# Transformer block: adaptive norm, S5, sliding and compressed attention, feed-forward

A Trainium2 kernel in Tile, and a series of changes to it. Each change is traced through the code, then its result is given.

The kernel computes one transformer block over 1024 tokens, with most matmuls in float32r on a high and a low part of each operand. A first part projects the normalised input, runs the S5 scan and builds the key and value pages. The attention phase is then planned: 16 `a` units and 32 `c` units each contribute small steps with a plan time, and `run_plan()` traces them sorted by that time. Scores go through the two PSUM tiles in `pairs`, short results through three banks that `tbank()` hands out, the value sum through `sg[3]`, and SBUF pages come from slot pools such as `b` with 41 slots and `s` with 6. Tracked reads and writes of each tile order the engines, and a 32-step feed-forward loop adds its result into `x2` and stores it.

## The kernel

This version passes the check below. Parts that the changes do not touch are left out, as marked.

~~~python
import math
from contextlib import ExitStack
import concourse.bass as bass
import concourse.tile as tile
from concourse import mybir
from concourse._compat import with_exitstack
F32 = mybir.dt.float32
F32R = mybir.dt.float32r
I32 = mybir.dt.int32
AF = mybir.ActivationFunctionType
ALU = mybir.AluOpType
AX = mybir.AxisListType
PSUM = bass.MemoryType.PSUM
S = 1024
D = 1024
DFF = 4096
NT = 8
KD = 8
NF = DFF // 128
NEG = -1e30
EPS = 1e-6
GELU_C = math.sqrt(2.0 / math.pi)
RND = 12582912.0
MAGIC = 0x5F3759DF - (3 << 23) - (1 << 31)
WGROUPS = (("su", 256), ("aq", 384), ("akv", 256), ("cq", 402), ("cmp", 256), ("ck", 256), ("cv", 256))
SLOTS = dict(k=(1088, 4), b=(1040, 41), r=(804, 2), s=(384, 6))
SMALL = 1240
TC = dict(schedule_with_timeline_sim=True)
LAG = 2
A_DUR, A_LEAD, A_GAP = 5.5, 6.0, 2.0
C_PART, C_FIX, C_LEAD, C_GAP, C_TAIL = 1.0, 0.5, 1.0, 2.0, 3.0
def r32(ap):
    return ap.bitcast(F32R)
@with_exitstack
def trunk(ctx: ExitStack, tc: tile.TileContext, I, out):
    nc = tc.nc
    V, G, A, PE = nc.vector, nc.gpsimd, nc.scalar, nc.tensor
    sb = ctx.enter_context(tc.tile_pool(name="sb", bufs=1))
    pp = ctx.enter_context(tc.tile_pool(name="pp", bufs=1, space=PSUM))
    dr = ctx.enter_context(tc.tile_pool(name="dr", bufs=1, space=bass.MemoryType.DRAM))
    made = [0]
    def page(n, tag="b"):
        assert n <= SLOTS[tag][0]
        made[0] += 1
        return sb.tile([128, n], F32, name=f"{tag}{made[0]}", tag=tag, bufs=SLOTS[tag][1])
    pairs = [pp.tile([128, 1024], F32, name=f"pp{i}") for i in range(2)]
    sg = [pp.tile([128, 512], F32, name=f"ps{i}") for i in range(4)]
    sAB = [p[:, 0:512] for p in pairs]
    small = sb.tile([128, SMALL], F32, name="small")
    small_at = [0]
    def cols(n):
        a = small_at[0]
        small_at[0] += n
        assert small_at[0] <= SMALL
        return small[:, a:a + n]
    def split_lo(eng, lo, src, hi):
        eng.tensor_tensor(out=r32(lo), in0=src, in1=hi, op=ALU.subtract)
    def copy_hi(hi, src, scale=1.0):
        A.activation(out=r32(hi), in_=src, func=AF.Copy, scale=scale)
    def ts(o, a, s, op, s2=None, op2=None, eng=V):
        if op2 is None:
            eng.tensor_scalar(out=o, in0=a, scalar1=s, scalar2=None, op0=op)
        else:
            eng.tensor_scalar(out=o, in0=a, scalar1=s, scalar2=s2, op0=op, op1=op2)
    def tt(o, a, b, op, eng=V):
        eng.tensor_tensor(out=o, in0=a, in1=b, op=op)
    def stt(o, a, s, b, op, op2, eng=V):
        eng.scalar_tensor_tensor(out=o, in0=a, scalar=s, in1=b, op0=op, op1=op2)
    def mm3(o, lh, ll, rh, rl, start, stop):
        PE.matmul(out=o, lhsT=r32(lh), rhs=r32(rh), start=start, stop=False)
        PE.matmul(out=o, lhsT=r32(lh), rhs=r32(rl), start=False, stop=False)
        PE.matmul(out=o, lhsT=r32(ll), rhs=r32(rh), start=False, stop=stop)
    def gelu2(dst, x, w):
        A.activation(out=w, in_=x, func=AF.Square)
        ts(w, w, 0.044715, ALU.mult, 1.0, ALU.add)
        tt(w, w, x, ALU.mult)
        A.activation(out=w, in_=w, func=AF.Tanh, scale=GELU_C)
        if dst is not None:
            stt(dst, w, 1.0, x, ALU.add, ALU.mult)
    c8, c8u, vec = page(128, "s")[0:8], page(128, "s")[0:8], page(128, "s")[0:110]
    X = [page(1024) for _ in range(NT)]
    slab_of = {}
    def load_slab(j):
        slab_of[j] = [page(1024), page(1024)]
        for v in range(2):
            nc.sync.dma_start(out=slab_of[j][v], in_=I["ada1"][j, v])
    def load_x(i):
        nc.sync.dma_start(out=X[i], in_=I["x"][0, i * 128:i * 128 + 128, :])
# ... lines 89 to 95 left out
    wide = sb.tile([128, 240], F32, name="wide")
# ... lines 97 to 100 left out
    ones = sb.tile([128, 128], F32, name="ones")
    G.memset(ones, 1.0)
    mhalf = cols(1)
    G.memset(mhalf, -0.5)
    def rstd_pool(dst, ss, n, width):
        ts(dst, ss, 1.0 / width, ALU.mult, EPS, ALU.add, eng=G)
        tt(dst, dst, mhalf.to_broadcast([128, n]), ALU.pow, eng=G)
    def rstd_newton(y, ss, t, width):
        ts(ss, ss, 1.0 / width, ALU.mult, EPS, ALU.add)
        ts(y.bitcast(I32), ss.bitcast(I32), 1, ALU.logical_shift_right)
        ts(y.bitcast(I32), y.bitcast(I32), -1, ALU.mult, MAGIC, ALU.add)
        for f in (64.0, 16.0, 4.0):
            tt(t, y, y, ALU.mult)
            stt(t, t, f, ss, ALU.mult, ALU.mult)
            stt(y, t, -3.0, y, ALU.add, ALU.mult)
# ... lines 116 to 119 left out
    A.activation(out=cT, in_=sg[2][:, 0:8], func=AF.Copy, scale=0.5)
    PE.transpose(sg[2][:, 128:238], vec, ident[0:110, 0:110])
    VT = cols(110)
    V.tensor_copy(out=VT, in_=sg[2][:, 128:238])
    n1g = VT[:, 0:8]
    bsc1 = cols(8)
    ts(bsc1, VT[:, 24:32], 1.0, ALU.add)
    gqA, gqC = cols(1), cols(1)
    ts(gqA, VT[:, 72:73], 0.125, ALU.mult)
    ts(gqC, VT[:, 74:75], 0.125, ALU.mult)
    wada = I["w_ada"][0]
    wg_at = {}
    at = 0
    for name, n in WGROUPS:
        wg_at[name] = (at, n)
        at += D * n
    hTh = [page(1024) for _ in range(KD)]
    hTl = [page(1024) for _ in range(KD)]
    def load_w(name, kk):
# ... lines 139 to 143 left out
        if 2 * m <= 1024:
            u = page(2 * m)
            hi, lo = u[:, 0:m], u[:, m:2 * m]
        else:
            hi, lo = page(m), page(m)
        copy_hi(hi, raw)
        split_lo(V, lo, raw, hi)
        return [(hi[:, e * n:e * n + n], lo[:, e * n:e * n + n]) for e in range(2)]
    ss1, rs1 = cols(8), cols(8)
    for i in range(NT):
        A.activation(out=page(1024, "k"), in_=X[i], func=AF.Square, accum_out=ss1[:, i:i + 1])
        if i % 2 == 1:
            rstd_pool(rs1[:, i - 1:i + 1], ss1[:, i - 1:i + 1], 2, D)
            for t in range(i - 1, i + 1):
                ts(X[t], X[t], rs1[:, t:t + 1], ALU.mult, 1.0, ALU.mult)
    s1, sh1 = cols(8), cols(8)
    for j in range(KD):
        if j not in slab_of:
# ... lines 162 to 164 left out
        wh, wl = wpair[j % 2]
        s0, w = slab_of[j]
        a = page(128, "s")
        ts(a, s0[:, 0:128], cT[:, 0:1], ALU.mult, 1.0, ALU.mult)
        for k in range(1, KD):
            stt(a, s0[:, k * 128:k * 128 + 128], cT[:, k:k + 1], a, ALU.mult, ALU.add)
        w3 = w.rearrange("p (k c) -> p k c", k=KD)
        tt(w3, w3, cT.rearrange("p (k o) -> p k o", o=1).to_broadcast([128, KD, 128]), ALU.mult, G)
        for m in (512, 256, 128):
            tt(w[:, 0:m], w[:, 0:m], w[:, m:2 * m], ALU.add, G)
        for v, a_, dst in ((0, a, s1), (1, w[:, 0:128], sh1)):
            pc = sg[2][:, 256 + 16 * v + j:257 + 16 * v + j]
            PE.matmul(out=pc, lhsT=a_, rhs=ones[:, 0:1], start=True, stop=True)
            if v == 0:
                ts(dst[:, j:j + 1], pc, bsc1[:, j:j + 1], ALU.add, n1g[:, j:j + 1], ALU.mult)
            else:
                ts(dst[:, j:j + 1], pc, VT[:, 16 + j:17 + j], ALU.add)
        hf = page(1024, "k")
        for half in range(2):
            b = sg[half]
            for i in range(4):
                PE.transpose(b[:, i * 128:i * 128 + 128], X[half * 4 + i][:, j * 128:j * 128 + 128], ident)
            A.activation(out=hf[:, half * 512:half * 512 + 512], in_=b, func=AF.Identity,
                         scale=s1[:, j:j + 1], bias=sh1[:, j:j + 1])
        V.tensor_copy(out=r32(hTh[j]), in_=hf)
        split_lo(V, hTl[j], hf, hTh[j])
        for t in range(NT):
            o = pairs[t // 4][:, (t % 4) * 256:(t % 4) * 256 + 256]
            mm3(o, hTh[j][:, t::8], hTl[j][:, t::8], wh, wl, j == 0 and t % 2 == 0, j == KD - 1 and t % 2 == 1)
    s5c, wgb = page(896), page(1024)
    dB, bgB = s5c[:, 0:256], s5c[:, 256:512]
    wgh, wgl = wgb[:, 0:512], wgb[:, 512:1024]
    CTr, CTn = s5c[:, 512:640], s5c[:, 640:768]
    Pf = s5c[:, 768:896].rearrange("q (i ri gp) -> q i ri gp", i=8, ri=2)
    prow = page(128, "s")[0:24]
    nc.sync.dma_start(out=prow, in_=I["s5r"])
    BB = page(512)
    Bv = BB.rearrange("q (w ri gp p) -> q w ri gp p", w=2, ri=2, gp=8)
    crow = page(256, "s")
    wgr = page(512, "r")
    nc.sync.dma_start(out=crow, in_=I["s5c"])
    nc.sync.dma_start(out=BB[:, 0:256], in_=I["s5b"])
# ... lines 207 to 209 left out
    split_lo(G, wgl, wgr, wgh)
    PE.transpose(sg[3][:, 0:24], prow, ident[0:24, 0:24])
    PE.transpose(sg[3][:, 128:256], crow[:, 0:128], ident)
    PE.transpose(sg[3][:, 256:384], crow[:, 128:256], ident)
    prm = cols(24)
    V.tensor_copy(out=prm, in_=sg[3][:, 0:24])
    V.tensor_copy(out=CTr, in_=sg[3][:, 128:256])
    ts(CTn, sg[3][:, 256:384], -1.0, ALU.mult)
    def exp_full(o, a, k, r, bits):
        ts(r, a, -88.0, ALU.max, 88.7, ALU.min)
        ts(k, r, 1.4426950408889634, ALU.mult, RND, ALU.add)
        ts(k, k, RND, ALU.subtract)
# ... lines 222 to 230 left out
        tt(o, o, k, ALU.mult)
    e1, e2, e3 = cols(8), cols(8), cols(8)
    step, lre, lim, ph, mag, xr = cols(8), cols(8), prm[:, 8:16], cols(8), cols(8), cols(8)
    exp_full(step, prm[:, 16:24], e1, e2, e3)
    ts(lre, prm[:, 0:8], -1e-4, ALU.min)
# ... lines 236 to 242 left out
    stt(ph, e1, -3.0199159819567e-07, ph, ALU.mult, ALU.add)
    ts(ph, ph, 3.1415925, ALU.min, -3.1415925, ALU.max)
    sn, cs = cols(8), cols(8)
    A.activation(out=sn, in_=ph, func=AF.Sin)
    A.activation(out=cs, in_=ph, func=AF.Sin, scale=0.5)
    tt(cs, cs, cs, ALU.mult)
    ts(cs, cs, -2.0, ALU.mult, 1.0, ALU.add)
    Pr = cols(144).rearrange("q (r ri gp) -> q r ri gp", r=9, ri=2)
    cw1, cw2 = cols(64), cols(64)
    def cmul(eng, o, a, b, w1, w2):
        m = a.shape[1]
        v1 = w1[:, 0:m * 16].rearrange("q (m ri gp) -> q m ri gp", m=m, ri=2)
        v2 = w2[:, 0:m * 16].rearrange("q (m ri gp) -> q m ri gp", m=m, ri=2)
        bc = lambda x: x.rearrange("q (m ri gp) -> q m ri gp", m=1, ri=1).to_broadcast([128, m, 2, 8])
        tt(v1, a, bc(b[:, 0, :]), ALU.mult, eng)
        tt(v2, a, bc(b[:, 1, :]), ALU.mult, eng)
        tt(o[:, :, 0, :], v1[:, :, 0, :], v2[:, :, 1, :], ALU.subtract, eng)
        tt(o[:, :, 1, :], v1[:, :, 1, :], v2[:, :, 0, :], ALU.add, eng)
# ... lines 261 to 291 left out
    AB = [page(1024), page(1024)]
    ABv = [x.rearrange("q (gp c) -> q gp c", gp=8) for x in AB]
    w4 = lambda b: b.rearrange("q (gp r p) -> q gp r p", gp=8, r=8)
    def outer(eng, o, w, pa, xa, pb, xb, op):
        pw = lambda x: x.rearrange("q r (gp o) -> q gp r o", o=1).to_broadcast([128, 8, 8, 16])
        xw = lambda x: x.rearrange("q gp (o p) -> q gp o p", o=1).to_broadcast([128, 8, 8, 16])
        tt(w4(o), pw(pa), xw(xa), ALU.mult, eng)
        tt(w4(w), pw(pb), xw(xb), ALU.mult, eng)
        tt(o, o, w, op, eng)
# ... lines 301 to 303 left out
    aq_d = dr.tile([S, 384], F32, name="aq_d")
    cq_d = dr.tile([S, 384], F32, name="cq_d")
    mixB_d = dr.tile([128, 4096], F32, name="mixB_d")
# ... lines 307 to 315 left out
    def heads(x, n):
        return x.rearrange("p (h d) -> p h d", h=n)
    def head_ss(dst, ps, n):
        s = page(384, "s")[:, 0:n * 64]
        A.activation(out=s, in_=ps, func=AF.Square)
        V.tensor_reduce(out=dst, in_=heads(s, n), axis=AX.X, op=ALU.add)
    def load_group(name):
        return [c for kk in range(KD // 2) for c in load_w(name, kk)]
    def project(w, n, evac):
        for t in range(NT):
            o = sg[t % 2][:, 0:n]
            for k in range(KD):
                mm3(o, hTh[k][:, t * 128:t * 128 + 128], hTl[k][:, t * 128:t * 128 + 128],
                    w[k][0], w[k][1], k == 0, k == KD - 1)
            evac(t, o)
    def evac_q(dram, r, gate=False):
        def f(t, o):
            s = page(384, "s")
            A.activation(out=s, in_=o[:, 0:384], func=AF.Copy)
            nc.sync.dma_start(out=dram[t * 128:t * 128 + 128, :], in_=s)
            head_ss(r[:, t * 6:t * 6 + 6], o[:, 0:384], 6)
            if gate:
                A.activation(out=gat[:, t], in_=o[:, 384:402], func=AF.Tanh, scale=0.5)
        return f
    def kstack(src, gain, dst):
        for half in range(2):
            b = sg[2 + half]
            for i in range(4):
                PE.transpose(b[:, i * 128:i * 128 + 128], src(half * 4 + i), ident)
            for kv in range(2):
                pr = slice(kv * 64, kv * 64 + 64)
                po = slice(64 - kv * 64, 128 - kv * 64)
                d = dst(kv)[:, half * 512:half * 512 + 512]
                A.activation(out=r32(d[pr]), in_=b[pr], func=AF.Identity, scale=gain[pr])
                stt(r32(d[po]), b[pr], gain[pr], d[pr], ALU.mult, ALU.subtract)
    def vstack(dst, src):
        sv = src.rearrange("p (kv d) -> p kv d", kv=2)
        dv = dst.rearrange("p (kv x d) -> p kv x d", kv=2, x=2)
        for kv in range(2):
            A.activation(out=r32(dv[:, kv, kv]), in_=sv[:, kv], func=AF.Copy)
            tt(r32(dv[:, kv, 1 - kv]), sv[:, kv], dv[:, kv, kv], ALU.subtract)
    def knorm(raw, r, n):
        tt(raw, raw, r.rearrange("p (t h o) -> p t h o", t=8, o=1).to_broadcast([128, 8, n, 64]), ALU.mult)
    def newton_in_place(r, n):
        V.tensor_copy(out=tq2[:, 0:n], in_=r)
        rstd_newton(r, tq2[:, 0:n], tq1[:, 0:n], 64)
# ... lines 362 to 376 left out
    def group_aq(w):
        project(w, 384, evac_q(aq_d, rqA))
        newton_in_place(rqA, 48)
    def group_akv(w):
        VA = [page(1024) for _ in range(2)]
        kraw = page(1024)
        krv = kraw.rearrange("p (t c) -> p t c", t=8)
        def evac(t, o):
            A.activation(out=krv[:, t], in_=o[:, 0:128], func=AF.Copy)
            head_ss(rkA[:, t * 2:t * 2 + 2], o[:, 0:128], 2)
            vstack(VA[t // 4][:, t % 4 * 256:t % 4 * 256 + 256], o[:, 128:256])
# ... lines 388 to 390 left out
        KA = [page(1024) for _ in range(2)]
        kstack(lambda t: krv[:, t], VT[:, 73:74], lambda kv: KA[kv])
        return KA, VA
    def group_cq(w):
        project(w, 402, evac_q(cq_d, rqC, True))
        newton_in_place(rqC, 48)
        ts(gates, gates, 0.5, ALU.mult, 0.5, ALU.add)
        g0 = gat.rearrange("p t (h b) -> p t h b", b=3)[:, 0, :, 0]
        ts(g0, g0, rowok, ALU.mult)
    def raw_pair():
        r = [page(1024) for _ in range(2)]
        return r, lambda t: r[t // 4][:, t % 4 * 256:t % 4 * 256 + 256]
    def group_cmp(w):
        both, raw = raw_pair()
        project(w, 256, lambda t, o: A.activation(out=raw(t), in_=o, func=AF.Copy))
        T2 = [page(1040) for _ in range(2)]
        for i in range(2):
            to_t2(lambda t: raw(t)[:, i * 128:i * 128 + 128], T2[i])
        return T2
    def group_ck(w):
        both, raw = raw_pair()
        def evac(t, o):
            A.activation(out=raw(t), in_=o, func=AF.Copy)
            head_ss(rkC[:, t * 4:t * 4 + 4], o, 4)
# ... lines 415 to 423 left out
    def group_cv(w):
        VC = [[page(1024) for _ in range(2)] for _ in range(2)]
        def evac(t, o):
            for br in range(2):
                vstack(VC[br][t // 4][:, t % 4 * 256:t % 4 * 256 + 256], o[:, br * 128:br * 128 + 128])
        project(w, 256, evac)
        return VC
    def s5_main():
# ... lines 432 to 437 left out
        W = [[page(1024) for _ in range(2)] for _ in range(2)]
# ... lines 439 to 441 left out
        Y = [page(1024) for _ in range(2)]
# ... lines 443 to 498 left out
    def s5_readout_table():
        CA = [page(1024), page(1024)]
        wc = page(1024)
        cv3 = lambda x: x.rearrange("q (gp p) -> q gp p", gp=8)
        pf = lambda ri: Pf[:, :, ri, :]
        outer(G, CA[0], wc, pf(0), cv3(CTr), pf(1), cv3(CTn), ALU.add)
        outer(G, CA[1], wc, pf(0), cv3(CTn), pf(1), cv3(CTr), ALU.subtract)
        return CA
    def s5_rotation_table():
# ... lines 508 to 511 left out
        T = [page(1024), page(1024)]
# ... lines 513 to 536 left out
        MG = page(1024)
# ... lines 538 to 541 left out
    def s5_carry(Sj, T, MG):
# ... lines 543 to 566 left out
        H = []
# ... lines 568 to 573 left out
    def s5_readout(Y, CA, H):
        BD = [[page(1024) for _ in range(2)] for _ in range(2)]
# ... lines 576 to 657 left out
    def compress(i, T2):
# ... lines 659 to 693 left out
        if i == 0:
# ... lines 695 to 700 left out
            for kv in range(2):
                d, e = Ksel[kv][:, 0:64], Kwin[kv][:, 1024:1088]
                s = kt[:, kv * 64:kv * 64 + 64]
                A.activation(out=r32(d[0:64]), in_=s, func=AF.Identity, scale=gc)
                stt(r32(d[64:128]), s, gc, d[0:64], ALU.mult, ALU.subtract)
                A.activation(out=r32(e[0:64]), in_=s, func=AF.Identity, scale=gc)
                V.tensor_copy(out=r32(e[64:128]), in_=d[64:128])
        else:
            for kv in range(2):
                s = kc[kv * 64:kv * 64 + 64]
                if kv == 1:
                    V.tensor_copy(out=hy[0:64, 64:128], in_=s)
                    s = hy[0:64, 64:128]
                dh = Vcmp[kv][0:64, kv * 64:kv * 64 + 64]
                dl = Vcmp[kv][0:64, 64 - kv * 64:128 - kv * 64]
                A.activation(out=r32(dh), in_=s, func=AF.Copy)
                tt(r32(dl), s, dh, ALU.subtract)
    mod_d = dr.tile([4, 1024], F32, name="mod_d")
    def ada2(v):
        a = page(1024)
        for k in range(KD):
            sl = page(1024)
            nc.sync.dma_start(out=sl, in_=wada[k * 128:k * 128 + 128, v * D:v * D + D])
            if k == 0:
                ts(a, sl, cT[:, 0:1], ALU.mult, 1.0, ALU.mult, eng=G)
            else:
                ts(sl, sl, cT[:, k:k + 1], ALU.mult, 1.0, ALU.mult, eng=G)
                tt(a, a, sl, ALU.add, G)
        r = page(1024)[0:1]
        nc.sync.dma_start(out=r, in_=I["rowv"][:, 1158 + (v - 2) * D:1158 + (v - 1) * D])
        for h in range(2):
            c = slice(h * 512, h * 512 + 512)
            PE.matmul(out=sg[3][0:1], lhsT=ones[:, 0:1], rhs=a[:, c], start=True, stop=True)
            tt(r[:, c], sg[3][0:1], r[:, c], ALU.add)
        if v == 4:
            g = page(1024)[0:1]
            nc.sync.dma_start(out=g, in_=I["rowv"][:, 5254:6278])
            stt(r, r, 1.0, g, ALU.add, ALU.mult)
        nc.sync.dma_start(out=mod_d[v - 2:v - 1, :], in_=r)
    def mod_row(dst, v):
        nc.sync.dma_start(out=dst, in_=mod_d[v - 2:v - 1, :].to_broadcast([128, 1024]))
    T, MG = s5_rotation_table()
# ... lines 743 to 746 left out
    H = s5_carry(Sj, T, MG)
    CA = s5_readout_table()
    KA, VA = group_akv(w)
# ... lines 750 to 757 left out
    KC = [page(1088, "k") for _ in range(4)]
    Ksel, Kwin = KC[0:2], KC[2:4]
    cmc, Vcb = page(896), page(256)
    b1B = cmc[:, 0:512].rearrange("p (i n) -> p i n", i=2)
    b2B = cmc[:, 512:640].rearrange("p (i n) -> p i n", i=2)
    w2c = cmc[:, 640:896].rearrange("p (i k n) -> p i k n", i=2, k=2)
    nc.sync.dma_start(out=cmc[:, 0:640], in_=I["rowv"][:, 512:1152].to_broadcast([128, 640]))
    nc.sync.dma_start(out=cmc[:, 640:896], in_=I["cw2"])
    Vcmp = [Vcb[:, i * 128:i * 128 + 128] for i in range(2)]
    ssk, rsk = cols(1), cols(1)
    compress(0, T2[0])
    ada2(3)
    group_ck(w)
    w = load_group("cv")
    compress(1, T2[1])
    ada2(4)
    VC = group_cv(w)
    ada2(5)
    mS, mWA, mCb = page(1024), page(896), page(512)
    mW, mA = mWA[:, 0:640], mWA[:, 640:896]
    for m in (mS, mWA, mCb):
        G.memset(m, 0.0)
    def causal(ap):
        G.affine_select(out=ap, in_=ap, pattern=[[-1, 128]], compare_op=ALU.is_ge, fill=NEG, base=0,
                        channel_multiplier=1)
    def far(ap):
        G.affine_select(out=ap, in_=ap, pattern=[[1, 128]], compare_op=ALU.is_gt, fill=NEG, base=0,
                        channel_multiplier=-1)
    far(mA[:, 0:128])
    causal(mA[:, 128:256])
    causal(mS[:, 896:1024])
    far(mW[:, 0:128])
    causal(mW[:, 512:640])
    G.affine_select(out=mCb.rearrange("p (n c) -> p n c", n=8), in_=mCb.rearrange("p (n c) -> p n c", n=8),
                    pattern=[[128, 8], [-16, 64]], compare_op=ALU.is_ge, fill=NEG, base=-31, channel_multiplier=1)
    nsink = cols(6)
    nc.sync.dma_start(out=nsink, in_=I["rowv"][:, 1152:1158].to_broadcast([128, 6]))
    ts(nsink, nsink, -1.0, ALU.mult)
    WO = {}
    def load_wo(f, ga1B):
        raw = page(1024)
        nc.sync.dma_start(out=raw, in_=I["wo"][f])
        stt(raw, raw, VT[:, 64 + f:65 + f], ga1B, ALU.mult, ALU.mult)
        h, l = page(1024), page(1024)
        copy_hi(h, raw)
        split_lo(V, l, raw, h)
        WO[f] = (h, l)
    s_i, t_i, s_n = [0], [0], [0]
    sm8, fin8 = cols(160), cols(8)
    def spair():
        s_i[0] += 1
        return pairs[s_i[0] % 2]
    def tbank():
        t_i[0] += 1
        return sg[t_i[0] % 3]
    def smalls():
        s_n[0] += 1
        a = (s_n[0] % 8) * 20
        return sm8[:, a:a + 20]
    plan = []
    def at(steps, t0, t1):
        for j, f in enumerate(steps):
            plan.append((t0 + (t1 - t0) * (j + 0.5) / len(steps), len(plan), f))
    def run_plan():
        for _, _, f in sorted(plan, key=lambda x: x[:2]):
            f()
        plan.clear()
    def q_steps(u, n, kv, dram, r, gcol):
        def load():
            raw = page(384, "s")
            nc.sync.dma_start(out=raw, in_=dram[n * 128:n * 128 + 128, :])
            q_raw[gcol is gqA, n] = raw
        def scale():
            qd = page(384, "s")
            c0 = n * 6 + kv * 3
            four = lambda x: x.to_broadcast([128, 3, 2, 64])
            tt(qd.rearrange("p (h o d) -> p h o d", h=3, o=2),
               four(q_raw[gcol is gqA, n][:, kv * 192:kv * 192 + 192].rearrange("p (h o d) -> p h o d", h=3, o=1)),
               four(r[:, c0:c0 + 3].rearrange("p (h o d) -> p h o d", o=1, d=1)), ALU.mult, G)
            u.append(qd)
        def turn():
            qd = u.pop()
            b = tbank()
            for g in range(3):
                PE.transpose(b[:, g * 128:g * 128 + 128], qd[:, g * 128:g * 128 + 128], ident)
            q = page(768)
            A.activation(out=r32(q[:, 0:384]), in_=b[:, 0:384], func=AF.Identity, scale=gcol)
            stt(r32(q[:, 384:768]), b[:, 0:384], gcol, q[:, 0:384], ALU.mult, ALU.subtract)
            u.append(q)
        return ([load] if kv == 0 else []) + [scale], [turn]
    def scores(S_, off, u, g, K, k0, w):
        done = 0
        while done < w:
            a = off + done
            m = min(w - done, 512 - a % 512)
            for p_ in range(2):
                PE.matmul(out=S_[:, a:a + m], lhsT=r32(u[:, p_ * 384 + g * 128:p_ * 384 + g * 128 + 128]),
                          rhs=r32(K[:, k0 + done:k0 + done + m]), start=(p_ == 0), stop=(p_ == 1))
            done += m
    def mask_max(S_, m, acc):
        V.tensor_tensor_reduce(out=S_, in0=S_, in1=m, scale=-1.0, scalar=1e30, op0=ALU.add, op1=ALU.min, accum_out=acc)
    def pv_steps(parts, o, first, last):
        got = []
        def turn(i):
            pf_, vs, nk = parts[i]
            b = tbank()
            for g in range(3):
                PE.transpose(b[0:nk, g * 128:g * 128 + 128], pf_(g), ident)
            u = page(768)
            copy_hi(u[0:nk, 0:384], b[0:nk, 0:384])
            split_lo(V, u[0:nk, 384:768], b[0:nk, 0:384], u[0:nk, 0:384])
            got.append(u)
        def mult(i):
            _, vs, nk = parts[i]
            for p_ in range(2):
                PE.matmul(out=o, lhsT=r32(vs[0:nk, :]), rhs=r32(got[i][0:nk, p_ * 384:p_ * 384 + 384]),
                          start=(first and i == 0 and p_ == 0), stop=(last and i == len(parts) - 1 and p_ == 1))
        def step(i):
            if i < len(parts):
                turn(i)
            if i >= LAG:
                mult(i - LAG)
        return [lambda i=i: step(i) for i in range(len(parts) + LAG)]
    def combine(dst, o, kv):
        mine, other = slice(kv * 64, kv * 64 + 64), slice(64 - kv * 64, 128 - kv * 64)
        t = page(384, "s")
        A.activation(out=t[mine], in_=o[other], func=AF.Copy)
        tt(dst[mine], o[mine], t[mine], ALU.add)
    def finish_steps(st, n, o_):
        def parts():
            o = o_()
            u = page(768)
            copy_hi(u[:, 0:384], o)
            split_lo(V, u[:, 384:768], o, u[:, 0:384])
            t = page(384, "s")
            A.activation(out=t, in_=o, func=AF.Square)
            st.append((u, t))
        def norm():
            u, t = st.pop()
            z = tbank()[:, 0:1]
            for g in range(3):
                PE.matmul(out=z, lhsT=t[:, g * 128:g * 128 + 128], rhs=ones[:, 0:1], start=(g == 0), stop=(g == 2))
            sm = fin8[:, n % 4 * 2:n % 4 * 2 + 2]
            V.tensor_copy(out=sm[:, 0:1], in_=z)
            rstd_pool(sm[:, 1:2], sm[:, 0:1], 1, 384)
            st.append(lambda i: (u[:, i * 128:i * 128 + 128], u[:, 384 + i * 128:512 + i * 128]))
            st.append(sm[:, 1:2])
        return [parts, norm]
    def proj_steps(n, fs, st):
        def quarter(dq):
            o = tbank()[:, 0:256]
            c = slice(dq * 256, dq * 256 + 256)
            for i, f in enumerate(fs):
                h, l = st[0](i)
                mm3(o, h, l, WO[f][0][:, c], WO[f][1][:, c], i == 0, i == len(fs) - 1)
            if st[1] is None:
                tt(x2[n][:, c], o, x2[n][:, c], ALU.add)
            else:
                stt(x2[n][:, c], o, st[1], x2[n][:, c], ALU.mult, ALU.add)
        return [lambda dq=dq: quarter(dq) for dq in range(4)]
    def a_soft(n, kv, u, parts):
        S_, sm = spair(), smalls()
        nm, l, es = sm[:, 0:3], sm[:, 3:6], sm[:, 6:9]
        c0, w, k0 = (0, 256, (n - 1) * 128) if n else (128, 128, 0)
        P = []
        for kb in ([n - 1, n] if n else [0]):
            c = 128 * (kb - n + 1)
            parts.append((lambda g, c=c: P[0][:, g * 256 + c:g * 256 + c + 128],
                          VA[kb // 4][:, kb % 4 * 256 + kv * 128:kb % 4 * 256 + kv * 128 + 128], 128))
        def mult():
            for g in range(3):
                scores(S_, g * 256 + c0, u[0], g, KA[kv], k0, w)
        def top():
            for g in range(3):
                a = g * 256 + c0
                mask_max(S_[:, a:a + w], mA[:, c0:256], nm[:, g:g + 1])
            ns = nsink[:, kv * 3:kv * 3 + 3]
            tt(nm, nm, ns, ALU.min)
            tt(es, nm, ns, ALU.subtract)
        def expo():
            P.append(page(768))
            for g in range(3):
                a = g * 256 + c0
                A.activation(out=P[0][:, a:a + w], in_=S_[:, a:a + w], func=AF.Exp, scale=-1.0, bias=nm[:, g:g + 1],
                             accum_out=l[:, g:g + 1])
            A.activation(out=es, in_=es, func=AF.Exp)
            tt(l, l, es, ALU.add)
            V.reciprocal(out=l, in_=l)
            for g in range(3):
                a = g * 256 + c0
                ts(P[0][:, a:a + w], P[0][:, a:a + w], l[:, g:g + 1], ALU.mult, 1.0, ALU.mult, eng=G)
        return [mult, top, expo]
    def c_soft(n, kv, br, u, parts):
        tail = n == NT - 1
        K = (Ksel if br == 1 else Kwin)[kv]
        k0 = 0 if br == 1 else max(0, n - 4) * 128
        w = 128 * (n + 1) if br == 1 else 128 * min(n + 1, 5)
        has_c = (br == 2) == tail
        W_ = w + (64 if has_c else 0)
        off = 0 if W_ <= 512 else 512 - W_ // 2
        key0 = (0 if has_c else 64) if br == 1 else k0
        at = 64 if (has_c and br == 1) else 0
        segs = [(br, at, w, mS[:, 1024 - w:1024] if br == 1 else mW[:, 640 - w:640])]
        if has_c:
            segs.append((0, 0 if br == 1 else w, 64, mCb[:, n * 64:n * 64 + 64]))
        sm = smalls()
        nm, l = sm[:, 0:9], sm[:, 9:18]
        gv = gat[:, n, kv * 9:kv * 9 + 9]
        Pts, Ss = [], []
        for b_, a, m, _ in segs:
            for kk in range(0, m, 128):
                if b_ == 0:
                    vs = Vcmp[kv]
                else:
                    kb = (k0 + kk) // 128
                    vs = VC[br - 1][kb // 4][:, kb % 4 * 256 + kv * 128:kb % 4 * 256 + kv * 128 + 128]
                nk = min(128, m - kk)
                parts.append((lambda g, a=a + kk, nk=nk: Pts[g][:, a:a + nk], vs, nk))
        def mult(g):
            Ss.append(spair())
            scores(Ss[g], off, u[0], g, K, key0, W_)
            for b_, a, m, mk in segs:
                i = g * 3 + b_
                mask_max(Ss[g][:, off + a:off + a + m], mk, nm[:, i:i + 1])
        def expo(g):
            Pt = page(W_)
            Pts.append(Pt)
            for b_, a, m, mk in segs:
                i = g * 3 + b_
                A.activation(out=Pt[:, a:a + m], in_=Ss[g][:, off + a:off + a + m], func=AF.Exp, scale=-1.0,
                             bias=nm[:, i:i + 1], accum_out=l[:, i:i + 1])
        def norm(g):
            i0, i1 = g * 3 + min(x[0] for x in segs), g * 3 + max(x[0] for x in segs) + 1
            if len(segs) == 2 and br == 2:
                i1, st = g * 3 + 3, 2
            else:
                st = 1
            lv = l[:, i0:i1:st]
            V.reciprocal(out=lv, in_=lv)
            tt(lv, lv, gv[:, i0:i1:st], ALU.mult)
            for b_, a, m, _ in segs:
                i = g * 3 + b_
                ts(Pts[g][:, a:a + m], Pts[g][:, a:a + m], l[:, i:i + 1], ALU.mult, 1.0, ALU.mult, eng=G)
        return [lambda: mult(0), lambda: (mult(1), expo(0)), lambda: (norm(0), mult(2), expo(1)),
                lambda: (norm(1), expo(2)), lambda: norm(2)]
    q_raw, o_of = {}, {}
    ga1B = page(1024)
    mod_row(ga1B, 2)
    x2 = [page(1024) for _ in range(NT)]
    for t in range(NT):
        nc.sync.dma_start(out=x2[t], in_=I["x"][0, t * 128:t * 128 + 128, :])
    for f in range(5):
        load_wo(f, ga1B)
    h2h = [None, None]
    h2l = [None, None]
    ss2, rs2 = cols(8), cols(8)
    sB = {}
    def norm2_steps(t):
        hf = t // 4
        hold = []
        def scale():
            if h2h[hf] is None:
                if not sB:
                    sB[3], sB[4] = page(1024), page(1024)
                    mod_row(sB[3], 3)
                    mod_row(sB[4], 4)
                h2h[hf] = [page(1024) for _ in range(4)]
                h2l[hf] = [page(1024) for _ in range(4)]
            h = page(1024)
            A.activation(out=h, in_=x2[t], func=AF.Square, accum_out=ss2[:, t:t + 1])
            rstd_pool(rs2[:, t:t + 1], ss2[:, t:t + 1], 1, D)
            stt(h, x2[t], rs2[:, t:t + 1], sB[4], ALU.mult, ALU.mult)
            tt(h, h, sB[3], ALU.add)
            hold.append(h)
        def turn(q4):
            b = tbank()
            for e in range(2):
                k = q4 * 2 + e
                PE.transpose(b[:, e * 128:e * 128 + 128], hold[0][:, k * 128:k * 128 + 128], ident)
            c = t % 4 * 128
            hh, hl = (x[hf][q4].rearrange("d (e t) -> d e t", e=2)[:, :, c:c + 128] for x in (h2h, h2l))
            bv = b[:, 0:256].rearrange("d (e t) -> d e t", e=2)
            copy_hi(hh, bv)
            split_lo(V, hl, bv, hh)
        return [scale], [lambda q4=q4: turn(q4) for q4 in range(4)]
    units = [("a", n, kv, 0) for n in range(NT) for kv in range(2)]
    units += [("c", n, kv, br) for n in reversed(range(NT)) for kv in range(2) for br in (1, 2)]
    def after_steps(m, n):
        st = []
        finish = finish_steps(st, n, lambda: o_of[m, n])
        if m == "c":
            return finish, proj_steps(n, [5, 6, 7], st)
        mb = []
        def load():
            t = page(512)
            nc.gpsimd.dma_start(out=r32(t).rearrange("p (x t) -> p x t", x=4),
                                in_=mixB_d.rearrange("p (x t) -> p x t", x=4)[:, :, n * 128:n * 128 + 128])
            mb.append(lambda i: (t[:, i * 128:i * 128 + 128], t[:, 256 + i * 128:384 + i * 128]))
            mb.append(None)
        return [load] + finish, proj_steps(n, [3, 4], mb) + proj_steps(n, [0, 1, 2], st)
    norm2_at = {(3, 1, 2): 7, (2, 0, 2): 6, (2, 1, 2): 5, (1, 0, 2): 4}
    T, Q, soft_end = 0.0, {}, -99.0
    for m, n, kv, br in units:
        parts = []
        if (m, n, kv) not in Q:
            Q[m, n, kv] = u = []
            pre, turn = q_steps(u, n, kv, *((aq_d, rqA, gqA) if m == "a" else (cq_d, rqC, gqC)))
        else:
            pre = turn = []
        if m == "a":
            soft = a_soft(n, kv, Q[m, n, kv], parts)
            dur, lead, gap = A_DUR, A_LEAD, A_GAP
        else:
            soft = c_soft(n, kv, br, Q[m, n, kv], parts)
            dur = len(parts) * C_PART + C_FIX
            lead, gap = dur * C_LEAD, C_GAP
        s0 = max(soft_end, T - lead - gap)
        soft_end = T - gap
        at(pre, s0 - 8, s0 - 5)
        at(turn, s0 - 3, s0 - 2)
        at(soft, s0, soft_end)
        if kv == 0 and br < 2:
            at([lambda m=m, n=n: o_of.update({(m, n): page(384, "s")})], T, T)
        o = sg[3][:, 0:384]
        values = pv_steps(parts, o, br < 2, br != 1)
        if br != 1:
            values.append(lambda m=m, n=n, kv=kv: combine(o_of[m, n], o, kv))
        at(values, T, T + dur)
        T += dur
        if kv == 1 and br != 1:
            fin, proj = after_steps(m, n)
            at(fin, T, T + 3)
            at(proj, T + 3, T + 3 + (9 if m == "a" else 2 + C_TAIL))
            T += 0 if m == "a" else C_TAIL
        if m == "c" and (n, kv, br) in norm2_at:
            at(sum(norm2_steps(norm2_at[n, kv, br]), []), T + 2, T + 8)
        if (m, n, kv) == ("a", NT - 1, 0):
            at([lambda f=f: load_wo(f, ga1B) for f in range(5, 8)], T, T + 3)
    run_plan()
    ga2B = None
    def load_ff(i):
        raw = page(1024, "k")
        nc.sync.dma_start(out=raw, in_=I["ff1"][i])
        a = (page(1024), page(1024))
        copy_hi(a[0], raw)
        split_lo(G, a[1], raw, a[0])
        raw = page(1024, "k")
        nc.sync.dma_start(out=raw, in_=I["w_ff2"][0, i * 128:i * 128 + 128, :])
        tt(raw, raw, ga2B, ALU.mult, G)
        b = (page(1024), page(1024))
        copy_hi(b[0], raw)
        split_lo(G, b[1], raw, b[0])
        return a, b
    def ff1(a, f, half):
        o = sAB[half]
        for k in range(KD):
            c = slice(k % 2 * 512, k % 2 * 512 + 512)
            w = slice(k * 128, k * 128 + 128)
            mm3(o, a[0][:, w], a[1][:, w], h2h[half][k // 2][:, c], h2l[half][k // 2][:, c], k == 0, k == KD - 1)
        r = page(512, "k")
        A.activation(out=r, in_=o, func=AF.Relu)
        A.activation(out=r, in_=r, func=AF.Square)
        c = slice(half * 512, half * 512 + 512)
        V.tensor_copy(out=r32(f[0][:, c]), in_=r)
        split_lo(V, f[1][:, c], r, f[0][:, c])
    def ff2(f, b, last):
        for t in range(NT):
            for dh in range(2):
                o = sg[(t * 2 + dh) % 4]
                s, c = slice(t * 128, t * 128 + 128), slice(dh * 512, dh * 512 + 512)
                mm3(o, f[0][:, s], f[1][:, s], b[0][:, c], b[1][:, c], True, True)
                tt(x2[t][:, c], o, x2[t][:, c], ALU.add)
            if last:
                nc.sync.dma_start(out=out[t * 128:t * 128 + 128, :], in_=x2[t])
    ga2B = page(1024)
    mod_row(ga2B, 5)
    nxt = load_ff(0)
    for t in (3, 2, 1, 0):
        for s in sum(norm2_steps(t), []):
            s()
    prev = None
    for i in range(NF):
        (a, b), nxt = nxt, None
        f = (page(1024), page(1024))
        ff1(a, f, 1)
        if i + 1 < NF:
            nxt = load_ff(i + 1)
        ff1(a, f, 0)
        if prev is not None:
            ff2(*prev, False)
        prev = (f, b)
    ff2(*prev, True)
def pack(inputs):
    import numpy as np
    I = {k: np.asarray(v) for k, v in inputs.items()}
    f = lambda a: np.ascontiguousarray(a)
# ... lines 1154 to 1163 left out
    s5r = np.concatenate([pair(I["s5_a_re"][0]), pair(I["s5_a_im"][0]),
                          pair(np.repeat(I["s5_log_step"][0][:, None], 64, axis=1))])
    s5b = np.stack([I[n][0].reshape(2, 8, 64, 16) for n in ("s5_b_re", "s5_b_im")])
    s5c = np.stack([I[n][0].reshape(2, 8, 16, 64) for n in ("s5_c_re", "s5_c_im")])
# ... lines 1168 to 1171 left out
    span = lambda *ab: np.concatenate([np.arange(a, b) for a, b in ab])
    cols = [span((640, 896)), span((0, 384)), span((384, 640)), span((896, 1280), (2048, 2066)),
            span((1280, 1408), (1664, 1792)), span((1408, 1664)), span((1792, 2048))]
    group = lambda a: a.reshape(4, 2, 128, -1).transpose(0, 2, 1, 3).reshape(-1)
    return dict(
        x=f(I["x"]), c8=f(I["c"].reshape(8, 128)), vec=f(vec), s5r=f(s5r),
        s5b=f(s5b.transpose(1, 3, 0, 2, 4).reshape(128, 256)),
        s5c=f(s5c.transpose(2, 3, 0, 1, 4).reshape(128, 256)),
        wglu=f(I["s5_w_glu"][0].reshape(2, 128, 256).transpose(1, 0, 2).reshape(128, 512)),
        rowv=f(np.concatenate([I["s5_d"][0], I["s5_b_glu"][0], I["cmp_b1"][0].reshape(-1), I["cmp_b2"][0].reshape(-1),
                               I["a_sinks"][0], I["b_ada"][0][2048:], I["norm2_g"][0]])[None]),
        cw1=f(I["cmp_w1"][0].reshape(2, 4, 4, 128, 256).transpose(0, 1, 3, 2, 4).reshape(2, 4, 128, 1024)),
        cw2=f(I["cmp_w2"][0].reshape(2, 2, 128, 64).transpose(2, 0, 1, 3).reshape(128, 256)),
        ada1=f(np.stack([wa[:, :, 1], wa[:, :, 0]]).transpose(3, 0, 2, 1, 4).reshape(8, 2, 128, 1024)),
        w_ada=f(I["w_ada"]),
        w_in=f(np.concatenate([group(wi[:, c]) for c in cols])),
        wo=f(np.concatenate([wog(wo[0:384]), wo[384:640].reshape(2, 128, 1024), wog(wo[640:1024])])),
        ff1=f(I["w_ff1"][0].reshape(8, 128, 32, 128).transpose(2, 1, 0, 3).reshape(32, 128, 1024)),
        w_ff2=f(I["w_ff2"]),
    )
def kernel(**inputs):
    import concourse.bacc as _bacc
    from concourse.bass_utils import run_bass_kernel_spmd as _run
    nc = _bacc.Bacc("TRN2", target_bir_lowering=False, num_devices=1)
    arrays = {f"in_{k}_dram": a for k, a in pack(inputs).items()}
    I = {k[3:-5]: nc.dram_tensor(k, a.shape, mybir.dt.from_np(a.dtype), kind="ExternalInput").ap()
         for k, a in arrays.items()}
    out = nc.dram_tensor("out_0_dram", (S, D), F32, kind="ExternalOutput").ap()
    with tile.TileContext(nc, **TC) as tc:
        trunk(tc, I, out)
    r = _run(nc, [arrays], core_ids=[0])
    return r.results[0]["out_0_dram"].reshape(1, S, D)
~~~

## The check

Each version is built for the chip and then run in the instruction-level simulator with its race detector on. The run must end, and the outputs must be finite and agree with the reference within bounds. A version can fail by a data race (a PSUM bank conflict among them), a semaphore race, a deadlock, NaN or inf, wrong values, a read of memory that it has not written, or a refusal by the build. The simulator fills memory that was never written with NaN and refuses most reads of bytes that still belong to an earlier tile. Tile gives a tile its slot at its first write; tiles of one tag take their slots in the order in which the code first writes them, while other ready work may be reordered; a deadlock over slots is found when the kernel is built.

## Change 1, to the kernel above

~~~diff
--- before.py
+++ after.py
@@ -897,7 +897,7 @@
             z = tbank()[:, 0:1]
             for g in range(3):
                 PE.matmul(out=z, lhsT=t[:, g * 128:g * 128 + 128], rhs=ones[:, 0:1], start=(g == 0), stop=(g == 2))
-            sm = fin8[:, n % 4 * 2:n % 4 * 2 + 2]
+            sm = smalls()
             V.tensor_copy(out=sm[:, 0:1], in_=z)
             rstd_pool(sm[:, 1:2], sm[:, 0:1], 1, 384)
             st.append(lambda i: (u[:, i * 128:i * 128 + 128], u[:, 384 + i * 128:512 + i * 128]))
~~~

The change has `norm` in `finish_steps` take its two columns from the `sm8` ring through `smalls()` instead of from `fin8`. Two things are to be checked: whether the columns `norm` draws during `run_plan()` are apart from the `nm` and `l` columns of any soft unit then live, and whether the rstd in `sm[:, 1:2]` stays unchanged until the last `quarter` has read it.

While the plan is built, 16 `a_soft` and 32 `c_soft` calls make 48 `smalls()` draws. `norm` draws inside `run_plan()`, so that of ("a", 5) makes draw 54, ring place 54 % 8 = 6. Unit ("a", 6, 1) made draw 14, also place 6. Its `top` is planned at 66.75 and its `expo` at 68.58; that `norm`, with T = 66, at 68.5. So between them `V.tensor_copy(out=sm[:, 0:1], in_=z)` replaces the negated maximum in `nm[:, 0:1]` by a sum of 384 squares. `expo` adds it as `bias`. The arguments pass 88.7, fp32 Exp overflows, and unmasked keys become inf.

The rstd is hit too. `norm` of ("a", 4), draw 53, place 5, runs at 57.5. Unit ("a", 6, 0), draw 13, has the same place, and its `top` at 61.25 overwrites the rstd before the quarters that read `st[1]`, from 63.06 on. That leaves `x2[4]` finite but wrong, which only the comparison with the reference shows; the inf in `expo` is met first.

Verdict: it produces NaN or inf.

Result: the version produced NaN or inf.

~~~text
NonfiniteError: dt.float32@pp0_63_set:[[1024, 128], [1, 256]]_acted has 16384 nonfinite elements, 50%
~~~

## Change 2, to the kernel above

~~~diff
--- before.py
+++ after.py
@@ -25,16 +25,24 @@
 WGROUPS = (("su", 256), ("aq", 384), ("akv", 256), ("cq", 402), ("cmp", 256), ("ck", 256), ("cv", 256))
 SLOTS = dict(k=(1088, 4), b=(1040, 41), r=(804, 2), s=(384, 6))
 SMALL = 1240
-TC = dict(schedule_with_timeline_sim=True)
-LAG = 2
-A_DUR, A_LEAD, A_GAP = 5.5, 6.0, 2.0
-C_PART, C_FIX, C_LEAD, C_GAP, C_TAIL = 1.0, 0.5, 1.0, 2.0, 3.0
 def r32(ap):
     return ap.bitcast(F32R)
 @with_exitstack
-def trunk(ctx: ExitStack, tc: tile.TileContext, I, out):
+def trunk(ctx: ExitStack, tc: tile.TileContext, I, out, tap=lambda name, ap: None, upto=99):
     nc = tc.nc
-    V, G, A, PE = nc.vector, nc.gpsimd, nc.scalar, nc.tensor
+    pinned = [()]
+    class Queue:
+        def __init__(self, name, engine):
+            self.name, self.engine = name, engine
+        def __getattr__(self, op):
+            f = getattr(self.engine, op)
+            def call(*a, **k):
+                ins = f(*a, **k)
+                if self.name in pinned[0]:
+                    tc.keep_in_program_order(ins)
+                return ins
+            return call
+    V, G, A, PE = (Queue(n, e) for n, e in (("V", nc.vector), ("G", nc.gpsimd), ("A", nc.scalar), ("P", nc.tensor)))
     sb = ctx.enter_context(tc.tile_pool(name="sb", bufs=1))
     pp = ctx.enter_context(tc.tile_pool(name="pp", bufs=1, space=PSUM))
     dr = ctx.enter_context(tc.tile_pool(name="dr", bufs=1, space=bass.MemoryType.DRAM))
@@ -191,6 +199,8 @@
         for t in range(NT):
             o = pairs[t // 4][:, (t % 4) * 256:(t % 4) * 256 + 256]
             mm3(o, hTh[j][:, t::8], hTl[j][:, t::8], wh, wl, j == 0 and t % 2 == 0, j == KD - 1 and t % 2 == 1)
+    tap("s1", s1)
+    tap("sh1", sh1)
     s5c, wgb = page(896), page(1024)
     dB, bgB = s5c[:, 0:256], s5c[:, 256:512]
     wgh, wgl = wgb[:, 0:512], wgb[:, 512:1024]
@@ -773,6 +783,16 @@
     ada2(4)
     VC = group_cv(w)
     ada2(5)
+    for kv in range(2):
+        tap(f"KA{kv}", KA[kv])
+        tap(f"Ksel{kv}", Ksel[kv])
+        tap(f"Kwin{kv}", Kwin[kv])
+        tap(f"Vcmp{kv}", Vcmp[kv][0:64])
+    tap("gates", gates)
+    tap("rqA", rqA)
+    tap("rqC", rqC)
+    if upto <= 3:
+        return
     mS, mWA, mCb = page(1024), page(896), page(512)
     mW, mA = mWA[:, 0:640], mWA[:, 640:896]
     for m in (mS, mWA, mCb):
@@ -803,7 +823,7 @@
         split_lo(V, l, raw, h)
         WO[f] = (h, l)
     s_i, t_i, s_n = [0], [0], [0]
-    sm8, fin8 = cols(160), cols(8)
+    sm8 = cols(160)
     def spair():
         s_i[0] += 1
         return pairs[s_i[0] % 2]
@@ -883,7 +903,7 @@
         t = page(384, "s")
         A.activation(out=t[mine], in_=o[other], func=AF.Copy)
         tt(dst[mine], o[mine], t[mine], ALU.add)
-    def finish_steps(st, n, o_):
+    def finish_steps(st, o_):
         def parts():
             o = o_()
             u = page(768)
@@ -897,7 +917,7 @@
             z = tbank()[:, 0:1]
             for g in range(3):
                 PE.matmul(out=z, lhsT=t[:, g * 128:g * 128 + 128], rhs=ones[:, 0:1], start=(g == 0), stop=(g == 2))
-            sm = fin8[:, n % 4 * 2:n % 4 * 2 + 2]
+            sm = smalls()
             V.tensor_copy(out=sm[:, 0:1], in_=z)
             rstd_pool(sm[:, 1:2], sm[:, 0:1], 1, 384)
             st.append(lambda i: (u[:, i * 128:i * 128 + 128], u[:, 384 + i * 128:512 + i * 128]))
@@ -916,7 +936,8 @@
                 stt(x2[n][:, c], o, st[1], x2[n][:, c], ALU.mult, ALU.add)
         return [lambda dq=dq: quarter(dq) for dq in range(4)]
     def a_soft(n, kv, u, parts):
-        S_, sm = spair(), smalls()
+        S_ = spair()
+        sm = smalls()
         nm, l, es = sm[:, 0:3], sm[:, 3:6], sm[:, 6:9]
         c0, w, k0 = (0, 256, (n - 1) * 128) if n else (128, 128, 0)
         P = []
@@ -1000,6 +1021,9 @@
                 ts(Pts[g][:, a:a + m], Pts[g][:, a:a + m], l[:, i:i + 1], ALU.mult, 1.0, ALU.mult, eng=G)
         return [lambda: mult(0), lambda: (mult(1), expo(0)), lambda: (norm(0), mult(2), expo(1)),
                 lambda: (norm(1), expo(2)), lambda: norm(2)]
+    LAG = 1
+    A_DUR, A_LEAD, A_GAP, C_PART, C_FIX, C_LEAD, C_GAP = 5.5, 6.0, 2.0, 1.0, 0.5, 1.0, 2.0
+    PIN = "PVA"
     q_raw, o_of = {}, {}
     ga1B = page(1024)
     mod_row(ga1B, 2)
@@ -1044,7 +1068,7 @@
     units += [("c", n, kv, br) for n in reversed(range(NT)) for kv in range(2) for br in (1, 2)]
     def after_steps(m, n):
         st = []
-        finish = finish_steps(st, n, lambda: o_of[m, n])
+        finish = finish_steps(st, lambda: o_of[m, n])
         if m == "c":
             return finish, proj_steps(n, [5, 6, 7], st)
         mb = []
@@ -1087,12 +1111,13 @@
         if kv == 1 and br != 1:
             fin, proj = after_steps(m, n)
             at(fin, T, T + 3)
-            at(proj, T + 3, T + 3 + (9 if m == "a" else 2 + C_TAIL))
-            T += 0 if m == "a" else C_TAIL
+            at(proj, T + 3, T + 3 + (9 if m == "a" else 5))
+            T += 0 if m == "a" else 3
         if m == "c" and (n, kv, br) in norm2_at:
             at(sum(norm2_steps(norm2_at[n, kv, br]), []), T + 2, T + 8)
         if (m, n, kv) == ("a", NT - 1, 0):
             at([lambda f=f: load_wo(f, ga1B) for f in range(5, 8)], T, T + 3)
+    pinned[0] = PIN
     run_plan()
     ga2B = None
     def load_ff(i):
@@ -1129,6 +1154,7 @@
                 tt(x2[t][:, c], o, x2[t][:, c], ALU.add)
             if last:
                 nc.sync.dma_start(out=out[t * 128:t * 128 + 128, :], in_=x2[t])
+    pinned[0] = ()
     ga2B = page(1024)
     mod_row(ga2B, 5)
     nxt = load_ff(0)
@@ -1197,7 +1223,7 @@
     I = {k[3:-5]: nc.dram_tensor(k, a.shape, mybir.dt.from_np(a.dtype), kind="ExternalInput").ap()
          for k, a in arrays.items()}
     out = nc.dram_tensor("out_0_dram", (S, D), F32, kind="ExternalOutput").ap()
-    with tile.TileContext(nc, **TC) as tc:
+    with tile.TileContext(nc) as tc:
         trunk(tc, I, out)
     r = _run(nc, [arrays], core_ids=[0])
     return r.results[0]["out_0_dram"].reshape(1, S, D)
~~~

The change pins PE, vector and scalar instructions of `run_plan()` to program order, drops the timeline-simulated schedule, sets `LAG` to 1, moves `norm` from `fin8` to `smalls()`, and adds inert taps. Two things are to be checked: whether the pinned order lets every `page` slot be released before an instruction needing it, and whether `norm`'s `sm8` columns stay apart from live `nm`, `l` and rstd values.

`b` has 41 slots. When unit ("c", 7, 0, 1), T = 88, reaches `turn(5)` at plan time 93.19, pages still to be read are 8 in `x2`, 4 in `VC`, `Vcb`, 3 masks and 16 in `WO`: 32. Three `Pt` of this unit and three of ("c", 7, 0, 2) make 38, the `q` of ("c", 7, 1) 39, the `u` and `mixB_d` pages of ("a", 7) 41. Even once `mult(4)` has freed the page of `turn(4)`, `copy_hi` wants one more.

Pinned, PE takes `turn(5)`, `mult(4)`, the third quarter of ("a", 7), `turn(6)`, then `mult(5)`, which reads the unwritten page. Behind it stand `turn(7)`, last reader of this unit's `Pt`; the remaining quarters, last readers of `WO[0]` to `WO[4]`, `u` and the `mixB_d` page; the next unit's transposes; and the `scores` on that `q`. No slot comes free.

`norm` of ("a", 5) makes draw 54, place 6, as did draw 14 of ("a", 6, 1). At 68.5 it falls between that unit's `top` and `expo` and spoils `nm`. That needs a run; the deadlock already stops the build.

Verdict: it deadlocks.

Result: the version deadlocked.

~~~text
DeadlockException: Deadlock detected!
Tile k852_7935 (needed by I-7936, InstDMACopy from kernel.py::1125) is waiting for a slot of tag 'k' of pool 'sb' (bufs=4); all of that tag's slots are held by k246_2576, k247_2577, k248_2578, k249_2579.
Tile b530_5092 (needed by I-5093, InstActivation from kernel.py::40) is waiting for a slot of tag 'b' of pool 'sb' (bufs=41); all of that tag's slots are held by b251_2581, b329_3198, b330_3199, b331_3200, b332_3201, b343_3497, b344_3498, b345_3499, b347_3525, b348_3526, b349_3527, b350_3528, b351_3529, b352_3530, b353_3531, b354_3532, b356_3544, b357_3545, b359_3551, b360_3552, b362_3558, b363_3559, b365_3565, b366_3566, b368_3572, b369_3573, b501_4866, b503_4878, b504_4879, b506_4896, b508_4908, b509_4909, b510_4915, b513_4928, b514_4929, b519_4989, b521_5005, b523_5016, b525_5043, b527_5064 [cut]
[cut]
~~~

## Change 3, to the kernel above

~~~diff
--- before.py
+++ after.py
@@ -1056,7 +1056,7 @@
             mb.append(None)
         return [load] + finish, proj_steps(n, [3, 4], mb) + proj_steps(n, [0, 1, 2], st)
     norm2_at = {(3, 1, 2): 7, (2, 0, 2): 6, (2, 1, 2): 5, (1, 0, 2): 4}
-    T, Q, soft_end = 0.0, {}, -99.0
+    T, Q = 0.0, {}
     for m, n, kv, br in units:
         parts = []
         if (m, n, kv) not in Q:
@@ -1071,11 +1071,10 @@
             soft = c_soft(n, kv, br, Q[m, n, kv], parts)
             dur = len(parts) * C_PART + C_FIX
             lead, gap = dur * C_LEAD, C_GAP
-        s0 = max(soft_end, T - lead - gap)
-        soft_end = T - gap
+        s0 = T - lead - gap
         at(pre, s0 - 8, s0 - 5)
         at(turn, s0 - 3, s0 - 2)
-        at(soft, s0, soft_end)
+        at(soft, s0, T - gap)
         if kv == 0 and br < 2:
             at([lambda m=m, n=n: o_of.update({(m, n): page(384, "s")})], T, T)
         o = sg[3][:, 0:384]
@@ -1087,8 +1086,8 @@
         if kv == 1 and br != 1:
             fin, proj = after_steps(m, n)
             at(fin, T, T + 3)
-            at(proj, T + 3, T + 3 + (9 if m == "a" else 2 + C_TAIL))
-            T += 0 if m == "a" else C_TAIL
+            at(proj, T + 3, T + 3 + (9 if m == "a" else 5))
+            T += 0 if m == "a" else 3
         if m == "c" and (n, kv, br) in norm2_at:
             at(sum(norm2_steps(norm2_at[n, kv, br]), []), T + 2, T + 8)
         if (m, n, kv) == ("a", NT - 1, 0):
~~~

The change drops the `soft_end` clamp, so a unit's soft steps may be planned before the previous unit's have ended, and writes `C_TAIL` as literals. Two things are to be checked: whether each score tile in `pairs` is read by its `expo` before a later unit's `scores` overwrites it, and whether the new order of first writes to `s` and `b` pages always leaves a slot to be freed.

An `a` unit's `expo` runs at T - 3; the next unit's `mult`, at T - 1.5, uses the other pair. Unit ("c", 7, 0, 1) takes the pair of ("a", 7, 1) in `mult(1)` at 80.05, after that unit's `expo` at 79.5. Among `c` units only (n, 1, 1) overlaps (n, 0, 2). For n = 6 its `mult(0)`, 2.15 before the earlier soft end, takes the pair that `expo(1)` read at 2.75 before; `mult(1)` at 0.45 follows `expo(2)` at 1.65. For n = 0 `mult(0)` ties with the earlier unit's third step at 264.75, and `len(plan)` puts the earlier unit first.

In plan order `s` holds at most one `raw`, two `qd`, one `o_of` page and two `t`: 6 slots. `b` is full at `turn(5)` of ("c", 7, 0, 1): 16 in `x2`, `VC`, `Vcb` and masks, 16 in `WO`, 2 from finishing ("a", 7), 3 + 3 `Pt`, one `q`: 41 of 41, as in the kernel above. Earlier `turn` pages are freed by `mult`, which needs no later page. The transposes of `turn(7)`, the last reads of this unit's three `Pt`, need no page either: their bank was last drawn by a `quarter`, not by `turn(5)`. Nothing holds PE to program order, so they may run first and free three slots.

Verdict: it passes the check.

Result: the version passed the check.

## Change 4, to the kernel above

~~~diff
--- before.py
+++ after.py
@@ -904,9 +904,9 @@
             st.append(sm[:, 1:2])
         return [parts, norm]
     def proj_steps(n, fs, st):
-        def quarter(dq):
-            o = tbank()[:, 0:256]
-            c = slice(dq * 256, dq * 256 + 256)
+        def half(dh):
+            o = tbank()
+            c = slice(dh * 512, dh * 512 + 512)
             for i, f in enumerate(fs):
                 h, l = st[0](i)
                 mm3(o, h, l, WO[f][0][:, c], WO[f][1][:, c], i == 0, i == len(fs) - 1)
@@ -914,9 +914,10 @@
                 tt(x2[n][:, c], o, x2[n][:, c], ALU.add)
             else:
                 stt(x2[n][:, c], o, st[1], x2[n][:, c], ALU.mult, ALU.add)
-        return [lambda dq=dq: quarter(dq) for dq in range(4)]
+        return [lambda: half(0), lambda: half(1)]
     def a_soft(n, kv, u, parts):
-        S_, sm = spair(), smalls()
+        S_ = spair()
+        sm = smalls()
         nm, l, es = sm[:, 0:3], sm[:, 3:6], sm[:, 6:9]
         c0, w, k0 = (0, 256, (n - 1) * 128) if n else (128, 128, 0)
         P = []
~~~

The change makes `proj_steps` produce each projection in two steps of 512 columns instead of four of 256, and splits one assignment in `a_soft`. Two things are to be checked: whether each 512-column `mm3` group fits the one bank that `tbank()` returns and is evacuated before that bank's reuse, and whether both `half` steps run after `st` is filled and cover all of `x2[n]`.

`tbank()` returns one of `sg[0]` to `sg[2]`, 512 fp32 columns, 2 KiB per partition. The Trainium skill's page "PSUM — Partial Sum Buffer" makes that one bank, the most one matmul may write, and `c` spans 512 columns. The start flag clears the whole bank's written-bits, yet no other group is open there: each step that draws a bank writes and evacuates it within that step, and the long value sum lies in `sg[3]`, outside the ring. The bank returns three draws later; its next write waits for the traced `tt` or `stt` read of the same tile.

For ("a", n), `load` fills `mb` at T + 0.5 and `norm` fills `st` at T + 2.5; the four halves run at T + 4.125, 6.375, 8.625 and 10.875. For ("c", n), `norm` is at T + 2.25 and the halves at T + 4.25 and T + 6.75. Each list of `fs` gets `half(0)` on columns 0 to 511 and `half(1)` on 512 to 1023, all of `x2[n]`. Slots still come free: where `b` is full, at `turn(5)` of ("c", 7, 0, 1), the `half(1)` that last reads the `mixB_d` page needs no page and only the bank of its `half(0)`, so it may run first. The split assignment in `a_soft` keeps its order.

Verdict: it passes the check.

Result: the version passed the check.

## Change 5, on top of change 3

~~~diff
--- before.py
+++ after.py
@@ -25,16 +25,24 @@
 WGROUPS = (("su", 256), ("aq", 384), ("akv", 256), ("cq", 402), ("cmp", 256), ("ck", 256), ("cv", 256))
 SLOTS = dict(k=(1088, 4), b=(1040, 41), r=(804, 2), s=(384, 6))
 SMALL = 1240
-TC = dict(schedule_with_timeline_sim=True)
-LAG = 2
-A_DUR, A_LEAD, A_GAP = 5.5, 6.0, 2.0
-C_PART, C_FIX, C_LEAD, C_GAP, C_TAIL = 1.0, 0.5, 1.0, 2.0, 3.0
 def r32(ap):
     return ap.bitcast(F32R)
 @with_exitstack
-def trunk(ctx: ExitStack, tc: tile.TileContext, I, out):
+def trunk(ctx: ExitStack, tc: tile.TileContext, I, out, tap=lambda name, ap: None, upto=99):
     nc = tc.nc
-    V, G, A, PE = nc.vector, nc.gpsimd, nc.scalar, nc.tensor
+    pinned = [()]
+    class Queue:
+        def __init__(self, name, engine):
+            self.name, self.engine = name, engine
+        def __getattr__(self, op):
+            f = getattr(self.engine, op)
+            def call(*a, **k):
+                ins = f(*a, **k)
+                if self.name in pinned[0]:
+                    tc.keep_in_program_order(ins)
+                return ins
+            return call
+    V, G, A, PE = (Queue(n, e) for n, e in (("V", nc.vector), ("G", nc.gpsimd), ("A", nc.scalar), ("P", nc.tensor)))
     sb = ctx.enter_context(tc.tile_pool(name="sb", bufs=1))
     pp = ctx.enter_context(tc.tile_pool(name="pp", bufs=1, space=PSUM))
     dr = ctx.enter_context(tc.tile_pool(name="dr", bufs=1, space=bass.MemoryType.DRAM))
@@ -191,6 +199,8 @@
         for t in range(NT):
             o = pairs[t // 4][:, (t % 4) * 256:(t % 4) * 256 + 256]
             mm3(o, hTh[j][:, t::8], hTl[j][:, t::8], wh, wl, j == 0 and t % 2 == 0, j == KD - 1 and t % 2 == 1)
+    tap("s1", s1)
+    tap("sh1", sh1)
     s5c, wgb = page(896), page(1024)
     dB, bgB = s5c[:, 0:256], s5c[:, 256:512]
     wgh, wgl = wgb[:, 0:512], wgb[:, 512:1024]
@@ -773,6 +783,16 @@
     ada2(4)
     VC = group_cv(w)
     ada2(5)
+    for kv in range(2):
+        tap(f"KA{kv}", KA[kv])
+        tap(f"Ksel{kv}", Ksel[kv])
+        tap(f"Kwin{kv}", Kwin[kv])
+        tap(f"Vcmp{kv}", Vcmp[kv][0:64])
+    tap("gates", gates)
+    tap("rqA", rqA)
+    tap("rqC", rqC)
+    if upto <= 3:
+        return
     mS, mWA, mCb = page(1024), page(896), page(512)
     mW, mA = mWA[:, 0:640], mWA[:, 640:896]
     for m in (mS, mWA, mCb):
@@ -803,7 +823,7 @@
         split_lo(V, l, raw, h)
         WO[f] = (h, l)
     s_i, t_i, s_n = [0], [0], [0]
-    sm8, fin8 = cols(160), cols(8)
+    sm8 = cols(160)
     def spair():
         s_i[0] += 1
         return pairs[s_i[0] % 2]
@@ -883,7 +903,7 @@
         t = page(384, "s")
         A.activation(out=t[mine], in_=o[other], func=AF.Copy)
         tt(dst[mine], o[mine], t[mine], ALU.add)
-    def finish_steps(st, n, o_):
+    def finish_steps(st, o_):
         def parts():
             o = o_()
             u = page(768)
@@ -897,7 +917,7 @@
             z = tbank()[:, 0:1]
             for g in range(3):
                 PE.matmul(out=z, lhsT=t[:, g * 128:g * 128 + 128], rhs=ones[:, 0:1], start=(g == 0), stop=(g == 2))
-            sm = fin8[:, n % 4 * 2:n % 4 * 2 + 2]
+            sm = smalls()
             V.tensor_copy(out=sm[:, 0:1], in_=z)
             rstd_pool(sm[:, 1:2], sm[:, 0:1], 1, 384)
             st.append(lambda i: (u[:, i * 128:i * 128 + 128], u[:, 384 + i * 128:512 + i * 128]))
@@ -916,7 +936,8 @@
                 stt(x2[n][:, c], o, st[1], x2[n][:, c], ALU.mult, ALU.add)
         return [lambda dq=dq: quarter(dq) for dq in range(4)]
     def a_soft(n, kv, u, parts):
-        S_, sm = spair(), smalls()
+        S_ = spair()
+        sm = smalls()
         nm, l, es = sm[:, 0:3], sm[:, 3:6], sm[:, 6:9]
         c0, w, k0 = (0, 256, (n - 1) * 128) if n else (128, 128, 0)
         P = []
@@ -1000,6 +1021,9 @@
                 ts(Pts[g][:, a:a + m], Pts[g][:, a:a + m], l[:, i:i + 1], ALU.mult, 1.0, ALU.mult, eng=G)
         return [lambda: mult(0), lambda: (mult(1), expo(0)), lambda: (norm(0), mult(2), expo(1)),
                 lambda: (norm(1), expo(2)), lambda: norm(2)]
+    LAG = 1
+    A_DUR, A_LEAD, A_GAP, C_PART, C_FIX, C_LEAD, C_GAP = 5.5, 6.0, 2.0, 1.0, 0.5, 1.0, 2.0
+    PIN = "PVA"
     q_raw, o_of = {}, {}
     ga1B = page(1024)
     mod_row(ga1B, 2)
@@ -1044,7 +1068,7 @@
     units += [("c", n, kv, br) for n in reversed(range(NT)) for kv in range(2) for br in (1, 2)]
     def after_steps(m, n):
         st = []
-        finish = finish_steps(st, n, lambda: o_of[m, n])
+        finish = finish_steps(st, lambda: o_of[m, n])
         if m == "c":
             return finish, proj_steps(n, [5, 6, 7], st)
         mb = []
@@ -1092,6 +1116,7 @@
             at(sum(norm2_steps(norm2_at[n, kv, br]), []), T + 2, T + 8)
         if (m, n, kv) == ("a", NT - 1, 0):
             at([lambda f=f: load_wo(f, ga1B) for f in range(5, 8)], T, T + 3)
+    pinned[0] = PIN
     run_plan()
     ga2B = None
     def load_ff(i):
@@ -1128,6 +1153,7 @@
                 tt(x2[t][:, c], o, x2[t][:, c], ALU.add)
             if last:
                 nc.sync.dma_start(out=out[t * 128:t * 128 + 128, :], in_=x2[t])
+    pinned[0] = ()
     ga2B = page(1024)
     mod_row(ga2B, 5)
     nxt = load_ff(0)
@@ -1196,7 +1222,7 @@
     I = {k[3:-5]: nc.dram_tensor(k, a.shape, mybir.dt.from_np(a.dtype), kind="ExternalInput").ap()
          for k, a in arrays.items()}
     out = nc.dram_tensor("out_0_dram", (S, D), F32, kind="ExternalOutput").ap()
-    with tile.TileContext(nc, **TC) as tc:
+    with tile.TileContext(nc) as tc:
         trunk(tc, I, out)
     r = _run(nc, [arrays], core_ids=[0])
     return r.results[0]["out_0_dram"].reshape(1, S, D)
~~~

The change pins PE, vector and scalar instructions of `run_plan()` to program order, drops the timeline-simulated schedule, sets `LAG` to 1, moves `norm` from `fin8` to `smalls()`, and adds inert taps. Two things are to be checked: whether `norm`'s `sm8` columns stay apart from those of overlapping soft units until last read, and whether the pinned order over unclamped soft steps lets every `page` slot come free.

Planning makes 48 `smalls()` draws, so `norm` of ("a", 5) makes draw 54, place 54 % 8 = 6, as did draw 14 of unit ("a", 6, 1). Unclamped, that unit's `top` is at 66.5 and its `expo` at 68.5. The `norm` is also at 68.5 and, planned earlier, goes first: it overwrites live `nm`. That harms only a run.

`b` has 41 slots. At `turn(5)` of ("c", 7, 0, 1), plan time 93.19, 8 are in `x2`, 4 in `VC`, one `Vcb`, 3 masks, 16 in `WO`: 32. Three `Pt` of this unit, three of ("c", 7, 0, 2), the `q` of ("c", 7, 1), and the `u` and `mixB_d` pages of ("a", 7) make 41. With the page of `turn(4)` freed by `mult(4)`, `copy_hi` still needs another.

Pinned PE reaches `mult(5)`, which reads that unwritten page. Behind it stand `turn(7)`, last reader of this unit's `Pt`; the last quarters on `WO[0]` to `WO[4]`, `u` and the `mixB_d` page; the next unit's transposes; and `mult(2)` on that `q`. Nothing is released, and the build stops before any run.

Verdict: it deadlocks.

Result: the version deadlocked.

~~~text
DeadlockException: Deadlock detected!
Tile k852_7935 (needed by I-7936, InstDMACopy from kernel.py::1124) is waiting for a slot of tag 'k' of pool 'sb' (bufs=4); all of that tag's slots are held by k246_2576, k247_2577, k248_2578, k249_2579.
Tile b530_5092 (needed by I-5093, InstActivation from kernel.py::40) is waiting for a slot of tag 'b' of pool 'sb' (bufs=41); all of that tag's slots are held by b251_2581, b329_3198, b330_3199, b331_3200, b332_3201, b343_3497, b344_3498, b345_3499, b347_3525, b348_3526, b349_3527, b350_3528, b351_3529, b352_3530, b353_3531, b354_3532, b356_3544, b357_3545, b359_3551, b360_3552, b362_3558, b363_3559, b365_3565, b366_3566, b368_3572, b369_3573, b500_4847, b501_4873, b504_4888, b505_4889, b507_4901, b509_4913, b510_4914, b513_4928, b514_4929, b519_4989, b521_5005, b523_5016, b524_5022, b526_5049 [cut]
[cut]
~~~
